# A change to a kernel

A Trainium2 kernel in raw Bass. Each change is traced through the code before it is run; then its result is given, and at the end why.

## The inputs

From the reference program:

~~~python
D_MODEL = 1024
BATCH = 1
SEQ = 256
DEPTH = 2
DEC_BATCH = 8
DEC_SEQ = 8
PAST_LEN = 1024
PAGE_SIZE = 128
N_A = DEPTH // 2
N_B = DEPTH - N_A
HEAD_DIM = 64
H_A = D_MODEL // HEAD_DIM
H_B = D_MODEL // HEAD_DIM
D_FF = ((8 * D_MODEL // 3 + 255) // 256) * 256
LORA_W = 64
LORA_A = 64
LORA_V = 32
LORA_G = 128
ATTN_BLOCK = 128
RMS_EPS = 1e-6
LNX_EPS = 64e-5
kernel_name = 'rwkv7_fox_yoco_macaron_step'
~~~

The reference program's inputs, by name, type and shape:

~~~text
x_prompt: float32 [1, 256, 1024]
x_sample: float32 [8, 8, 1024]
cache_k: float32 [80, 128, 16, 64]
cache_v: float32 [80, 128, 16, 64]
cache_logf: float32 [80, 128, 16]
state_wkv: float32 [1, 8, 16, 64, 64]
state_shift: float32 [1, 8, 1024]
page_table: int32 [8, 8]
ffn_norm: float32 [2, 2, 1024]
ffn_w_in: float32 [2, 2, 1024, 5632]
ffn_w_out: float32 [2, 2, 2816, 1024]
mix_norm: float32 [2, 1024]
rw_mu: float32 [1, 6, 1024]
rw_w_rkv: float32 [1, 3, 1024, 1024]
rw_w0: float32 [1, 1024]
rw_w1: float32 [1, 1024, 64]
rw_w2: float32 [1, 64, 1024]
rw_a0: float32 [1, 1024]
rw_a1: float32 [1, 1024, 64]
rw_a2: float32 [1, 64, 1024]
rw_v0: float32 [0, 1024]
rw_v1: float32 [0, 1024, 32]
rw_v2: float32 [0, 32, 1024]
rw_g1: float32 [1, 1024, 128]
rw_g2: float32 [1, 128, 1024]
rw_k_k: float32 [1, 1024]
rw_k_a: float32 [1, 1024]
rw_r_k: float32 [1, 16, 64]
rw_lnx_w: float32 [1, 1024]
rw_lnx_b: float32 [1, 1024]
rw_w_o: float32 [1, 1024, 1024]
kv_norm: float32 [1024]
w_kv: float32 [1024, 2048]
k_norm: float32 [64]
w_f: float32 [1024, 16]
b_f: float32 [16]
fox_w_q: float32 [1, 1024, 1024]
fox_q_norm: float32 [1, 64]
fox_w_o: float32 [1, 1024, 1024]
~~~

## The kernel

This version passes the check below. Parts that the changes do not touch are left out, as marked.

~~~python
from contextlib import ExitStack
import numpy as np
import concourse.bass as bass
from concourse import mybir
P = 128
D = 1024
DT = D // P
TP, BS, TS = 256, 8, 64
T = TP + TS
QS = TS // BS
H, HD = 16, 64
HP = H // 2
# ... lines 13 to 15 left out
PAGES = PAST // PAGE
C = 64
CHUNKS = T // C
# ... lines 19 to 25 left out
I32 = mybir.dt.int32
# ... lines 27 to 32 left out
def plan_tiles():
    first, owner = {}, []
    def add(name, n, who="d"):
        first[name] = len(owner)
        owner.extend(who * n if len(who) == 1 else who)
# ... lines 38 to 63 left out
    def inverse(n):
        for lv in levels(n):
            add(f"Z{n}_{lv}", 2, "a")
            if n and lv == 1:
                add(f"yc{n - 1}", 1, "a")
# ... lines 69 to 75 stand in the diff
                add(f"rep{n - 1}", 4)
    add("Ga0", 2)
# ... lines 78 to 82 left out
    for c in range(CHUNKS):
# ... lines 84 to 88 left out
        if n < CHUNKS:
            add(f"Gb{n}", 2)
            add(f"tokV{n}", 1, "a")
# ... lines 92 to 104 stand in the diff
        add(f"SS{p}", 2, "a")
        if p == 0:
# ... lines 107 to 169 left out
def levels(c):
    return [1, 2, 3, 4, 5] if c < CHUNKS - 1 else [1, 2]
def const_arrays():
    i = np.arange(P)
    head, tok = i // C, i % C
# ... lines 175 to 180 left out
    m["center"] = np.eye(P) - same / HD
    m["eye2"] = tok[:, None] == np.arange(C)[None, :]
# ... lines 183 to 192 stand in the diff
    chunk_mask[:, TP::QS] = 0
    m["chunk"] = chunk_mask
    seq_mask = np.ones((P, T))
# ... lines 196 to 221 left out
def build(nc, A, O):
    first, owner = plan_tiles()
# ... lines 224 to 227 left out
    freed = {"d": [0], "a": [0]}
# ... lines 229 to 241 left out
    with ExitStack() as ctx:
        def sb(name, shape, dt=F32):
            return ctx.enter_context(nc.sbuf_tensor(name, shape, dt))
        sems = {}
        def S(name):
            if name not in sems:
                sems[name] = ctx.enter_context(nc.semaphore(name))
            return sems[name]
# ... lines 250 to 252 left out
                nc.sbuf_tensor("arena", [P, 11 * TW], F32) as arena, nc.sbuf_tensor("extra", [P, 2048], F32) as extra:
# ... lines 254 to 264 left out
        ps = ctx.enter_context(nc.psum_tensor("ps", [P, 8, 512], F32))
# ... lines 266 to 274 left out
        def K(name):
            return const[:, at[name][0]:at[name][1]]
# ... lines 277 to 279 left out
        ident, ones, pair = K("ident"), K("ones"), K("pair")
# ... lines 281 to 313 left out
        tile_done = S("tile_done")
        dve_freed = S("dve_freed_bank")
        act_freed = S("act_freed_bank")
        def bank(t, n=512, rows_=P):
            return ps[0:rows_, t % 8, 0:n]
# ... lines 319 to 328 left out
        def part(s, hi):
            slot, k, _ = slabs[s]
# ... lines 331 to 344 left out
        def buf(j, n=1):
            if j < 5:
                x = xn_f[:, j * 512:(j + n) * 512]
            elif j < 21:
                x = ring[:, (j - 5) // 8, (j - 5) % 8 * 512:((j - 5) % 8 + n) * 512]
            else:
                x = extra[:, (j - 21) * 512:(j - 21 + n) * 512]
            return x.rearrange("p (m c) -> p m c", m=HP)
        X_, D_, W_ = (buf(j) for j in (0, 3, 4))
        Z_ = sb("Z", [P, 512])[:, :].rearrange("p (m c) -> p m c", m=HP)
        center_r = sb("center_r", [P, P], F32R)[:, :]
        def by_head(j, n):
            x = buf(j, n)
            return x.rearrange("p m c -> p (m c)").rearrange("p (h c) -> p h c", h=H)
# ... lines 359 to 372 stand in the diff
        halves_of = [slice(0, HD), slice(HD, P)]
        def S0_(b):
            return A_(6 + b % 2)[:, :, b // 2 * C:(b // 2 + 1) * C]
# ... lines 376 to 383 left out
        Bc, Kc, Vc = ([x[:, c] for c in range(CHUNKS)] for x in by_chunk)
# ... lines 385 to 398 left out
        V_BUFFERS = 11
# ... lines 400 to 409 left out
        def k_page_in(b, j):
            G = b * PAGES + j
            return S(f"k_page{G % K_BUFFERS}"), 16 * (G // K_BUFFERS + 1)
        def v_page_in(b, j):
            if b < BS - 1:
                G = b * PAGES + j
# ... lines 416 to 431 left out
        upto = Z_.rearrange("p m c -> p (m c)")[:, 0:P]
        FT_, LF = extra[0:H, 0:T], extra[0:H, T:2 * T]
        lw = [extra[0:H, (2 + j) * T:(3 + j) * T] for j in range(4)]
# ... lines 435 to 446 stand in the diff
        P_TURNED = [(out_bank + n) % 8 for n in (6, 7)]
# ... lines 448 to 453 left out
        def states_stored(eng):
            for j in range(3):
                eng.wait_ge(S(f"state_out{j}"), 16 * len(range(j, HP, 3)))
        block = ctx.enter_context(nc.Block())
        @block.sync
        def _(sp):
            free_at = [None] * SLOTS
            def load(slot, pieces, frees):
                if free_at[slot]:
                    sp.wait_ge(*free_at[slot])
                for dst, src in pieces:
                    sp.dma_start(dst, src).then_inc(S(f"slab{slot}"), 16)
# ... lines 466 to 475 left out
            def load_dense(name, G=None):
                for q in range(4):
                    s = first_slab[name] + q
                    load_slab(s, cols(dense[name], 0, DT, 256 * q, 256))
                    free_after(s, tile_done, tl(name, 2 * q + 1) + 1)
                    if G is not None:
                        group_page(G + q)
            def load_ffn(n, between=None, G=None):
# ... lines 484 to 542 left out
            def store_states(p):
                sp.wait_ge(act_freed, freed["a"][first[f"SS{p}"] + 2])
# ... lines 545 to 561 left out
            free_after(s, tile_done, first["wo"] + DT)
# ... lines 563 to 570 stand in the diff
            def load_k(b, j):
                G = b * PAGES + j
# ... lines 573 to 576 left out
            def load_v(b, j):
                if b == BS - 1:
                    sp.wait_ge(S("page_turned"), b * PAGES + j + 1)
                elif b * PAGES + j >= V_BUFFERS:
# ... lines 581 to 586 stand in the diff
            sp.wait_ge(S("k_grouped"), 16 * BS * PAGES)
            for q in range(2):
# ... lines 589 to 596 stand in the diff
            for j in range(4):
# ... lines 598 to 606 left out
            def keys(G0, G1):
                for G in range(G0, G1):
                    load_k(G // PAGES, G % PAGES)
# ... lines 610 to 626 left out
            for i in range(6):
                t, g, j = first["y"] + i, i % 3, i // 3
                sp.wait_ge(*((act_freed, freed["a"][t + 1]) if i % 2 else (dve_freed, freed["d"][t + 1])))
                dst = O["y_prompt"][0, g * P:(g + 1) * P] if g < 2 else O["y_sample"].rearrange("b t d -> (b t) d")
# ... lines 631 to 634 left out
        def _(pe):
            def begin(t):
                if t >= 8:
                    who = owner[t - 8]
                    pe.wait_ge({"d": dve_freed, "a": act_freed}[who], freed[who][t - 7])
            def end(mm):
                mm.then_inc(tile_done, 1)
# ... lines 642 to 648 left out
            def dve_done(t):
                pe.wait_ge(dve_freed, freed["d"][t + 1])
            def act_done(t):
                pe.wait_ge(act_freed, freed["a"][t + 1])
# ... lines 653 to 885 left out
            for k in range(DT):
                pe.wait_ge(S("gate_mixed"), k + 1)
# ... lines 888 to 902 stand in the diff
                    begin(t)
                    for w in waits:
                        w(hf)
                    for q in range(4):
                        mm = body(4 * hf + q, t % 8, q)
                    end(mm)
            def mmul(out, lhsT, rhs, start=True, stop=True):
                return pe.matmul(out, lhsT, rhs, start=start, stop=stop)
            def both(out, lhsT, rhs, start=True, stop=True):
                for pr in halves_of:
                    mm = pe.matmul(out(pr), lhsT(pr), rhs(pr), start=start, stop=stop)
                return mm
            def o(b_, q, n=C, off=0):
                return lambda pr: ps[pr, b_, q * n + off:q * n + off + C]
            def o_wide(b_, q):
                return lambda pr: ps[pr, b_, q * P:(q + 1) * P].rearrange("p (s c) -> p s c", s=2)
            def at_(x, p, c0=0):
                return lambda pr: x[pr, p, c0:c0 + C]
            def eye2(pr):
# ... lines 922 to 936 left out
            def tokens(name, src, c):
                t = first[f"tok{name}{c}"]
                begin(t)
                x = src.rearrange("p m c -> p (m c)")
                for j in range(4):
                    mm = pe.transpose(ps[:, t % 8, j * P:(j + 1) * P], x[:, j * P:(j + 1) * P], ident)
                end(mm)
# ... lines 944 to 953 left out
            def bonus_totals(c):
                t = first[f"bo{c}"]
                begin(t)
                pe.wait_ge(S("rk_ready"), c + 1)
                end(mmul(bank(t).rearrange("p (m c) -> p m c", m=HP), pair, chunk(bonus, c)))
# ... lines 959 to 966 left out
            def spread(c):
                pe.wait_ge(S("y_rn"), c + 1)
                for g in range(4):
# ... lines 970 to 972 left out
                    for j in range(2):
                        mm = mmul(ps[:, t % 8, j * C:(j + 1) * C], K(f"rep{j}")[r, :], rn_[r, :])
                    end(mm)
            def own_state(hf):
# ... lines 977 to 983 stand in the diff
                        for j in range(2):
                            cc, to = p * T + TP + (4 * g + j) * QS, q * P + g * C + j * QS
                            for e, pr in enumerate(halves_of):
# ... lines 987 to 991 left out
                                if (q, g, j) == (3, 1, 1):
                                    end(mm)
# ... lines 994 to 1025 stand in the diff
                for g in range(2):
                    for e in range(2):
                        r = slice(64 * e + 32 * g, 64 * e + 32 * g + 32)
# ... lines 1029 to 1061 left out
            for c in range(CHUNKS):
                n, two = c + 1, c % 2
                sample = n == CHUNKS
# ... lines 1065 to 1078 left out
                halves(f"X{c}", solve_rhs,
# ... lines 1080 to 1082 left out
                       dve_done(first[f"S{c - 1}"] + hf if c else first[f"G{'ab'[hf]}{c}"] + 1))
                if not sample:
# ... lines 1085 to 1091 stand in the diff
                        begin(t)
                        for q in range(4):
# ... lines 1094 to 1114 left out
                if not sample:
# ... lines 1116 to 1119 left out
                    halves(f"S{c}", lambda p, b_, q: heads(b_, q, lambda h_: BK_tok[two][:, h_, :],
                                                          lambda h_: UV[two][:, h_, :], p, True),
                           lambda hf: act_done(first[f"tokK{c}"]),
                           lambda hf: act_done(first[f"U{c}"] + hf))
                else:
# ... lines 1125 to 1138 stand in the diff
                    sample_values(p)
                sample_removals(p)
# ... lines 1141 to 1481 left out
        def _(act):
            def filled(t):
                act.wait_ge(tile_done, t + 1)
# ... lines 1485 to 1630 left out
            def copy_halves(name, dst):
                for hf in range(2):
                    filled(first[name] + hf)
                    act.activation(dst[:, 4 * hf:4 * hf + 4, :],
                                   bank(first[name] + hf, 256).rearrange("p (m c) -> p m c", m=4), ACT.Copy
                                   ).then_inc(act_freed, 1)
            def copy_tokens(name, to):
                t = first[name]
                filled(t)
                for i, rows_ in enumerate(halves_of):
                    x = ps[rows_, t % 8, :].rearrange("p (q e c) -> p q e c", q=4, e=2)
                    for e in range(2):
                        ins = act.activation(to(i, e), x[:, :, e, :], ACT.Copy)
                ins.then_inc(act_freed, 1)
            def own_half(dst):
                return lambda i, e: dst[halves_of[e], 2 * i + e:H:4, :]
            def other_half(dst):
                return lambda i, e: dst[halves_of[1 - e], 2 * i + e:H:4, :]
            def by_pair(dst):
                return lambda i, e: dst[halves_of[e], i:HP:2, :]
            def copy_removals(c):
                def bank_half(hf, e):
                    return ps[halves_of[1 - e], (first[f"U{c}"] + hf) % 8, 0:256].rearrange("p (m c) -> p m c", m=4)
                for hf in range(2):
                    filled(first[f"U{c}"] + hf)
                    for e in range(2):
                        ins = act.activation(UV[c % 2][halves_of[1 - e], 8 * hf + e:8 * hf + 8:2, :], bank_half(hf, e),
                                             ACT.Copy)
                    ins.then_inc(S("removals") if c == CHUNKS - 1 else act_freed, 1)
                if c == CHUNKS - 1:
                    for hf in range(2):
# ... lines 1662 to 1680 stand in the diff
                yc = bank(t).rearrange("p (m c) -> p m c", m=HP)
                act.activation(y_sq[c], yc, ACT.Square).then_inc(S("y_sq"), 1)
                act.activation(chunk(Yf, c), yc, ACT.Copy).then_inc(act_freed, 1)
            def deviation(c):
                filled(first[f"var{c}"])
                act.activation(rn_, bank(first[f"var{c}"], C), ACT.Sqrt, bias=eps_ln, scale=1.0 / HD
                               ).then_inc(act_freed, 1)
# ... lines 1688 to 1692 left out
            def wo_high(c):
                act.wait_ge(S("wo_raw"), c + 1)
                act.activation(chunk(AR_(3), c), chunk(Yf, c), ACT.Copy).then_inc(S("wo_hi"), 1)
            def own_state(hf):
                for e, pr in enumerate(halves_of):
                    t = first[f"own_state{hf}"] + e
                    filled(t)
                    for x, rows_ in enumerate(halves_of):
                        src = ps[rows_, t % 8, :].rearrange("p (y s x c) -> p s y x c", s=2, x=2, c=2 * QS)
                        dst = own_TY[pr, :, 4 * hf:4 * hf + 4, :].rearrange("p s m (g x c) -> p s (m g) x c", g=2, x=2)
                        ins = act.activation(dst[:, :, :, x, :], src[:, :, :, x, :], ACT.Copy)
# ... lines 1704 to 1722 stand in the diff
            for m in range(DT):
                filled(first["g2"] + m)
                act.activation(gf[:, m, :], bank(first["g2"] + m, T), ACT.Copy).then_inc(act_freed, 1)
# ... lines 1726 to 1753 stand in the diff
                if p >= 3:
                    act.wait_ge(S(f"state_out{p % 3}"), 16 * (p // 3))
                for g in range(2):
                    t = first[f"SS{p}"] + g
                    filled(t)
                    act.activation(state_out[p % 3][:, g * 256:(g + 1) * 256], bank(t, 256), ACT.Copy).then_inc(act_freed, 1)
# ... lines 1760 to 1771 left out
            act.wait_ge(dve_freed, freed["d"][first["wo"] + DT])
            act.activation(wf_hi, w_f, ACT.Copy).then_inc(S("wf_hi"), 1)
# ... lines 1774 to 1955 left out
        def _(dve):
            steps = [0]
            def link(ins):
                steps[0] += 1
                ins.then_inc(S("dve_step"), 1)
                dve.wait_ge(S("dve_step"), steps[0])
            def filled(t):
                dve.wait_ge(tile_done, t + 1)
            def free(ins, n=1):
                ins.then_inc(dve_freed, n)
            TT, TS_, STT, CP = dve.tensor_tensor, dve.tensor_scalar, dve.scalar_tensor_tensor, dve.tensor_copy
# ... lines 1967 to 2205 left out
            dve.wait_ge(dve_freed, freed["d"][first["kk_rep"] + DT])
            Ep, Em = A_(6), A_(9)
            r_k = par[:, row_of["rw_r_k"] // P, row_of["rw_r_k"] % P:row_of["rw_r_k"] % P + DT]
            def scan_inputs(cs):
                n = cs.stop - cs.start
# ... lines 2211 to 2267 stand in the diff
                              ).then_inc(S("D_ready"), 1)
            def bonus_out(c):
                t = first[f"bo{c}"]
                filled(t)
                free(TT(chunk(bonus, c), bank(t).rearrange("p (m c) -> p m c", m=HP), Vc[c], ALU.mult))
            def inverse_deviation(c):
                dve.wait_ge(act_freed, freed["a"][first[f"var{c}"] + 1])
                dve.reciprocal(rn_, rn_).then_inc(S("y_rn"), 1)
            def scaled(c):
# ... lines 2277 to 2281 left out
                dve.wait_ge(dve_freed, freed["d"][first[f"rep{c}"] + 4])
                dve.sem_inc(S("y_scaled"), 4)
# ... lines 2284 to 2289 stand in the diff
                dve.wait_ge(S("wo_hi"), c + 1)
                low(chunk(AR_(9), c), chunk(Yf, c), chunk(AR_(3), c)).then_inc(S("wo_split"), 1)
            def scale_states(hf):
                filled(first[f"own_state{hf}"] + 1)
                for j in range(2):
                    x = A_(6 + j)[:, 4 * hf:4 * hf + 4, 0:4 * C].rearrange("p m (g c) -> p m g c", c=C)
                    w = Ef[:, 4 * hf:4 * hf + 4, TP + QS * j + QS - 1:T:2 * QS].unsqueeze(3).to_broadcast([P, 4, 4, C])
# ... lines 2297 to 2333 stand in the diff
            inverse(0)
            for c in range(CHUNKS):
                n, two = c + 1, c % 2
                sample = n == CHUNKS
# ... lines 2338 to 2343 stand in the diff
                        hs = slice(4 * hf, 4 * hf + 4)
                        wc = Ef[:, hs, (c + 1) * C - 1:(c + 1) * C].to_broadcast([P, 4, C])
                        if c == 0:
                            free(TT(S_[n % 2][:, hs, :], four(t), wc, ALU.mult))
# ... lines 2348 to 2354 stand in the diff
                        filled(t)
                        hs = slice(4 * hf, 4 * hf + 4)
                        dve.wait_ge(act_freed, freed["a"][first[f"own_state{hf}"] + 2])
# ... lines 2358 to 2375 stand in the diff
                        for dst, src in ((B_last, Bc[n]), (K_last, Kc[n])):
# ... lines 2377 to 2383 stand in the diff
            inverse_deviation(CHUNKS - 1)
# ... lines 2385 to 2693 left out
            dve.wait_ge(dve_freed, freed["d"][first["down3"] + DT])
# ... lines 2695 to 2700 left out
        def _(pool):
# ... lines 2702 to 2708 left out
            pool.wait_ge(dve_freed, freed["d"][first["shift_out"] + 2])
            rows_sh = arena[0:BS + 1, 3 * TW:3 * TW + D]
            pool.dma_start(O["shift_prompt"].rearrange("n b d -> (n b) d"), rows_sh[0:1, :]).then_inc(S("shift_stored"), 16)
# ... lines 2712 to 2739 stand in the diff
                               W_[e * HD:(e + 1) * HD, :, :]).then_inc(S("wkv_prompt_out"), 16)
            pool.wait_ge(tile_done, first[f"Y{CHUNKS - 2}"] + 2)
            def masked(name, j, src, p):
                pool.tensor_tensor(BK[p % 2][:, j, :, :], src[:, p, :].unsqueeze(1).to_broadcast([P, 4, C]),
                                   K("quarter").unsqueeze(2).to_broadcast([P, 4, C]), ALU.mult).then_inc(S(name), 1)
            pool.wait_ge(act_freed, freed["a"][first[f"tokK{CHUNKS - 1}"] + 1])
            for p in range(HP):
                if p >= 2:
                    pool.wait_ge(tile_done, first[f"SS{p - 2}"] + 2)
                masked("K_masked", 1, K_sample, p)
                masked("B_masked", 0, B_sample, p)
            for name, src in (("v", v_tok), ("k", k_tok)):
                for g in range(3):
                    t = first[name + "_tok"] + 2 * g + 2
                    pool.wait_ge(*((dve_freed, freed["d"][t]) if name == "k" else (act_freed, freed["a"][t])))
                    if g < 2:
                        dst = O[name + "_prompt"][0, g * P:(g + 1) * P].rearrange("t h d -> t (h d)")
                    else:
                        dst = O[name + "_sample"].rearrange("b t h d -> (b t) (h d)")
                    pool.dma_start(dst, src[0:P if g < 2 else TS, g, :]).then_inc(S(name + "_stored"), 16)
# ... lines 2760 to 2834 left out
def kernel(**inputs):
# ... lines 2836 to 2846 left out
    for name, shape in _OUTS:
        O[name] = nc.dram_tensor("out_" + name, shape, F32, kind="ExternalOutput").ap()
# ... lines 2849 to 2851 left out
~~~

## The check

Each version is built for the chip and then run in the instruction-level simulator with its race detector on. The run must end, and the outputs must be finite and agree with the reference within bounds. A version can fail by a data race, a semaphore race, a deadlock, NaN or inf, wrong values, a read of memory that it has not written, or a refusal by the build. The simulator fills memory that was never written with NaN and refuses most reads of bytes that still belong to an earlier tile.

## Change 1, to the kernel above

~~~diff
--- before.py
+++ after.py
@@ -69,7 +69,13 @@
             if n == CHUNKS - 1:
                 add(f"own_state{lv - 1}", 2, "a")
                 add(f"tok{'BK'[lv - 1]}{n}", 1, "a")
+            elif n and lv in (2, 3):
+                add(f"tok{'BK'[lv - 2]}{n}", 1, "a")
+            elif n and lv > 3:
+                add(f"state_in{2 * n + lv - 6}", 1, "a")
             add(f"DD{n}_{lv}", 2)
+            if n and lv == 5:
+                add(f"bo{n - 1}", 1)
             if n and lv == 1:
                 add(f"var{n - 1}", 1, "a")
             if n and lv == 2:
@@ -92,13 +98,11 @@
             add(f"S{c}", 2)
         add(f"Y{c}", 2)
         if n < CHUNKS:
-            if n < CHUNKS - 1:
-                add(f"tokB{n}", 1, "a")
-                add(f"tokK{n}", 1, "a")
-            add(f"state_in{c}", 2)
             if n == CHUNKS - 1:
+                for b in range(BS - 2, BS):
+                    add(f"state_in{b}", 1, "a")
                 add("wkv_prompt", 2)
-            add(f"bo{c}", 1)
+                add(f"bo{c}", 1)
             inverse(n)
     c = CHUNKS - 1
     for p in range(HP):
@@ -183,10 +187,11 @@
     ch = np.arange(C)[None, :]
     for kind, seq in (("p", True), ("s", s // QS == ch // QS)):
         m["gram_" + kind] = np.concatenate([(s < ch) & seq, (s <= ch) & seq], 1)
-        m["first_" + kind] = (s + 1 == ch) & (ch % 2 == 1) & seq
-    for lv in range(1, 6):
+    half = np.arange(C // 2)[None, :]
+    m["first"] = s == 2 * half
+    for lv in range(1, 5):
         b = 2 ** lv
-        m[f"join{lv}"] = (s // (2 * b) == ch // (2 * b)) & (s // b % 2 == 0) & (ch // b % 2 == 1)
+        m[f"join{lv}"] = (s // (2 * b) == half // b) & (s // b % 2 == 1)
     m["later"] = i[:, None] > i[None, :]
     chunk_mask = np.ones((P, T))
     chunk_mask[:, 0:TP:C] = 0
@@ -359,14 +364,13 @@
         G = [by_head(5, 4), by_head(9, 4)]
         UV, BK_tok = [by_head(13, 2), by_head(1, 2)], [by_head(15, 2), by_head(17, 2)]
         K_sample, B_sample, U_sample = buf(15), buf(16), buf(1)
-        join_, DT_, S_ = [buf(19), buf(20)], [buf(21), buf(22)], [buf(23), buf(24)]
+        DT_, S_ = [buf(21), buf(22)], [buf(23), buf(24)]
         own_TY = G[1].rearrange("p h c -> p (h c)")[:, 0:1024].rearrange("p (s m c) -> p s m c", s=2, m=HP)
         own_T, own_Y = own_TY[:, 0, :, :], own_TY[:, 1, :, :]
         BK = [G[1].rearrange("p h c -> p (h c)")[:, (j + 2) * 512:(j + 3) * 512].rearrange(
             "p (e b i) -> p e b i", e=2, b=4) for j in range(2)]
         B_last, K_last = DT_[1], S_[1]
         state_out = [x.rearrange("p m c -> p (m c)") for x in (X_, Z_, D_)]
-        LR1 = [W_ if c else X_ for c in range(CHUNKS)]
         y_sq = [W_ if c == CHUNKS - 1 else X_ for c in range(CHUNKS)]
         rn_ = rs[:, 0:C]
         state_in = [slot_(2)[:, SLAB + j * D:SLAB + (j + 1) * D] for j in range(2)]
@@ -435,12 +439,14 @@
         nF = extra_r[:, 1664:2048]
         head_pick = extra_r[:, 608:608 + H]
         FIRST_CONST = at["ones"][1]
-        join_count, turn_count = {}, {}
+        turn_count = {}
         for c in range(CHUNKS):
             for lv in levels(c):
-                join_count[c, lv] = len(join_count)
-                if lv != levels(c)[-1]:
-                    turn_count[c, lv] = len(turn_count) + 1
+                if lv < 5:
+                    turn_count[c, lv] = 2 * len(turn_count) + 1
+        def even_blocks(x, lv):
+            return x[..., 0:C // 2] if lv == 5 else x.rearrange(
+                "p (g e b) -> p g e b" if len(x.shape) == 2 else "p m (g e b) -> p m g e b", e=2, b=2 ** lv)[..., 0, :]
         out_bank = first["fo"] % 8
         SCORES = [[(out_bank + 2 * j + n) % 8 for n in range(2)] for j in range(2)]
         FOX, OUT = (out_bank + 4) % 8, (out_bank + 5) % 8
@@ -563,8 +569,6 @@
             load_ffn(1, None, 32)
             load_dense("kk", 60)
             load_dense("vv", 0)
-            load_ffn(2)
-            load_dense("q")
             def page_of(b, j):
                 G = b * PAGES + j
                 return sp.value_load(pt_sb[0:1, G:G + 1], min_val=0, max_val=A["cache_k"].shape[0] - 1)
@@ -581,6 +585,10 @@
                     sp.wait_ge(S("v_page_free"), b * PAGES + j - V_BUFFERS + 1)
                 sp.dma_start(v_page(b, j), A["cache_v"][bass.ds(page_of(b, j), 1)].rearrange("a t h d -> (a t) (h d)")
                              ).then_inc(v_page_in(b, j)[0], 16)
+            for j in range(V_BUFFERS - PAGES):
+                load_v(1, j)
+            load_ffn(2)
+            load_dense("q")
             sp.wait_ge(tile_done, first["down2"] + DT)
             for j in range(PAGES):
                 load_v(0, j)
@@ -589,8 +597,6 @@
                 sp.wait_ge(tile_done, first["q"] + 2 * q + 2)
                 for j in range(4 * q, 4 * q + 4):
                     load_k(j // PAGES, j % PAGES)
-            for j in range(V_BUFFERS - PAGES):
-                load_v(1, j)
             for j in range(4, 8):
                 load_k(1, j)
             sp.wait_ge(tile_done, first["q"] + DT)
@@ -888,15 +894,14 @@
                 mm = pe.matmul(bank(t, T), g1[:, k, :], xn[:, k, :], start=(k == 0), stop=(k == DT - 1))
             end(mm)
             mixed_gemm("v", 2, 3)
-            def states_in(c):
-                for b in (2 * c, 2 * c + 1):
-                    t = first[f"state_in{c}"] + b % 2
-                    begin(t)
-                    pe.wait_ge(S(f"state_in{b % 2}"), 16 * (b // 2 + 1))
-                    for p in range(HP):
-                        mm = pe.transpose(ps[:, t % 8, p * HD:(p + 1) * HD],
-                                          state_in[b % 2][0:HD, p * P:(p + 1) * P], ident[0:HD, 0:HD])
-                    end(mm)
+            def states_in(b):
+                t = first[f"state_in{b}"]
+                begin(t)
+                pe.wait_ge(S(f"state_in{b % 2}"), 16 * (b // 2 + 1))
+                for p in range(HP):
+                    mm = pe.transpose(ps[:, t % 8, p * HD:(p + 1) * HD],
+                                      state_in[b % 2][0:HD, p * P:(p + 1) * P], ident[0:HD, 0:HD])
+                end(mm)
             def halves(name, body, *waits):
                 for hf in range(2):
                     t = first[name] + hf
@@ -977,7 +982,7 @@
                 t = first[f"own_state{hf}"]
                 for e in range(2):
                     begin(t + e)
-                dve_done(first[f"state_in{CHUNKS - 2}"] + 1)
+                act_done(first[f"state_in{BS - 1}"])
                 for q in range(4):
                     p = 4 * hf + q
                     for g in range(2):
@@ -994,32 +999,51 @@
             def own_pairs(pr, cc):
                 return own[pr, :, cc:cc + 3 * QS].rearrange("p s (x i) -> p s x i", i=QS)[:, :, 0::2, :]
             def inverse(c):
-                lvs = levels(c)
-                DT = DT_[c % 2]
-                for n_lv, lv in enumerate(lvs):
-                    join = join_[join_count[c, lv] % 2]
-                    halves(f"Z{c}_{lv}", lambda p, b_, q: both(o(b_, q), at_(join, p), at_(D_, p)),
-                           lambda hf: pe.wait_ge(S("join_ready"), join_count[c, lv] + 1),
-                           lambda hf: dve_done(first[f"DD{c}_{lvs[n_lv - 1]}"] + hf) if n_lv else
-                           pe.wait_ge(S("D_ready"), c + 1))
+                lvs, two = levels(c), c % 2
+                DT = DT_[two]
+                def narrow(b_, q, pr, rows_=HD):
+                    return ps[pr.start:pr.start + rows_, b_, q * 32:q * 32 + 32]
+                def removed(lv):
+                    def body(p, b_, q):
+                        for i, pr in enumerate(halves_of):
+                            out, d = narrow(b_, q, pr), even_blocks(D_[pr, p, :], lv)
+                            if lv < 5:
+                                out = out.rearrange("p (g b) -> p g b", b=2 ** lv)
+                            mm = pe.matmul(out, G[two][pr, 2 * p + 1 - i, 0:C], d, start=True, stop=True)
+                        return mm
+                    return body
+                def joined(p, b_, q):
+                    for pr in halves_of:
+                        mm = pe.matmul(narrow(b_, q, pr), DT[pr, p, :], Z_[pr, p, 0:32], start=True, stop=True)
+                    return mm
+                def joined_turned(p, b_, q):
+                    for pr in halves_of:
+                        mm = pe.matmul(narrow(b_, q, pr, 32), Z_[pr, p, 0:32], DT[pr, p, 32:C], start=True, stop=True)
+                    return mm
+                for lv in lvs:
+                    if lv == 1:
+                        pe.wait_ge(S("D_ready"), c + 1)
+                    halves(f"Z{c}_{lv}", removed(lv),
+                           lambda hf: dve_done(first[f"DD{c}_{lv - 1}"] + hf if lv > 1 else first[f"Gb{c}"] + 1))
                     if c and lv == 1:
                         centred(c - 1)
                     if c == CHUNKS - 1:
                         own_state(lv - 1)
                         pe.wait_ge(S("last_ready"), lv)
                         tokens("BK"[lv - 1], (B_last, K_last)[lv - 1], c)
-                    if n_lv:
-                        pe.wait_ge(S("DT_turned"), turn_count[c, lvs[n_lv - 1]])
-                    if lv != lvs[-1]:
-                        halves(f"DD{c}_{lv}", lambda p, b_, q: both(o(b_, q), at_(DT, p), at_(Z_, p)),
-                               lambda hf: act_done(first[f"Z{c}_{lv}"] + hf))
-                    else:
-                        halves(f"DD{c}_{lv}", lambda p, b_, q: both(o(b_, q), at_(Z_, p), at_(DT, p)),
-                               lambda hf: act_done(first[f"Z{c}_{lv}"] + hf))
+                    elif c and lv in (2, 3):
+                        tokens("BK"[lv - 2], (Bc, Kc)[lv - 2][c], c)
+                    elif c and lv > 3:
+                        states_in(2 * c + lv - 6)
+                    halves(f"DD{c}_{lv}", joined_turned if lv == 5 else joined,
+                           lambda hf: act_done(first[f"Z{c}_{lv}"] + hf),
+                           lambda hf: pe.wait_ge(S("DT_turned"), turn_count[c, lv - 1] + hf) if lv > 1 else None)
                     if c and lv == 1:
                         variance(c - 1)
                     if c and lv == 2:
                         spread(c - 1)
+                    if c and lv == 5:
+                        bonus_totals(c - 1)
             def sample_tokens(p, x, src):
                 t = first[f"SS{p}"]
                 uv = BK[p % 2][:, 1 - x]
@@ -1085,7 +1109,8 @@
                     grams("a", n)
                 halves(f"U{c}", lambda p, b_, q: both(o(b_, q), at_(DT_[two], p), at_(X_, p)),
                        lambda hf: act_done(first[f"X{c}"] + hf),
-                       lambda hf: dve_done(first[f"DD{c}_{levels(c)[-1]}"] + hf))
+                       lambda hf: pe.wait_ge(S("DT_turned"), turn_count[c, levels(c)[-1]] + hf) if sample else
+                       dve_done(first[f"DD{c}_{levels(c)[-1]}"] + hf))
                 def outputs_of_state():
                     for hf in range(2):
                         t = first[f"Y{c}"] + hf
@@ -1125,14 +1150,12 @@
                     sample_values(0)
                 outputs_of_chunk()
                 if not sample:
-                    if n < CHUNKS - 1:
-                        tokens("B", Bc[n], n)
-                        tokens("K", Kc[n], n)
-                    states_in(c)
                     if n == CHUNKS - 1:
+                        states_in(BS - 2)
+                        states_in(BS - 1)
                         halves("wkv_prompt", lambda p, b_, q: both(o(b_, q), at_(S_[n % 2], p), eye2),
                                lambda hf: dve_done(first[f"S{c}"] + hf))
-                    bonus_totals(c)
+                        bonus_totals(c)
                     inverse(n)
             for p in range(HP):
                 if p:
@@ -1662,19 +1685,19 @@
                         for e in range(2):
                             ins = act.activation(U_sample[halves_of[e], 4 * hf:4 * hf + 4, :], bank_half(hf, e), ACT.Copy)
                         ins.then_inc(act_freed, 1)
-            def copy_removal_products(c):
-                if c == 1:
-                    act.wait_ge(S("rk_ready"), 1)
-                elif c:
-                    act.wait_ge(S("join_ready"), join_count[c - 1, levels(c - 1)[-1]] + 1)
-                    act.wait_ge(S("DT_ready"), c)
+            def unit_blocks(c):
+                act.activation(DT_[c % 2], K("eye2").unsqueeze(1).to_broadcast([P, HP, C]), ACT.Copy
+                               ).then_inc(S("DT_unit"), 1)
+            def copy_removed(c, lv):
                 for hf in range(2):
-                    for e in range(2):
-                        act.wait_ge(dve_freed, freed["d"][first[f"G{'ab'[hf]}{c}"] + e + 1])
-                        pr = halves_of[1 - e]
-                        ins = act.activation(LR1[c][pr, 4 * hf:4 * hf + 4, :],
-                                             G[c % 2][pr, 8 * hf + e:8 * hf + 8:2, 0:C], ACT.Copy)
-                ins.then_inc(S("LR1_ready"), 1)
+                    t = first[f"Z{c}_{lv}"] + hf
+                    filled(t)
+                    act.activation(Z_[:, 4 * hf:4 * hf + 4, 0:32], bank(t, 128).rearrange("p (m c) -> p m c", m=4),
+                                   ACT.Copy).then_inc(act_freed, 1)
+            def copy_state(b):
+                t = first[f"state_in{b}"]
+                filled(t)
+                act.activation(S0_(b), bank(t).rearrange("p (m i) -> p m i", m=HP), ACT.Copy).then_inc(act_freed, 1)
             def centred(c):
                 t = first[f"yc{c}"]
                 filled(t)
@@ -1704,19 +1727,26 @@
                     ins.then_inc(act_freed, 1)
             def inverse(c):
                 for lv in levels(c):
-                    copy_halves(f"Z{c}_{lv}", Z_)
+                    copy_removed(c, lv)
                     if c and lv == 1:
                         centred(c - 1)
                     if c == CHUNKS - 1:
                         own_state(lv - 1)
                         copy_tokens(f"tok{'BK'[lv - 1]}{c}", by_pair((B_sample, K_sample)[lv - 1]))
+                    elif c and lv == 2:
+                        copy_tokens(f"tokB{c}", other_half(BK_tok[c % 2]))
+                    elif c and lv == 3:
+                        copy_tokens(f"tokK{c}", own_half(BK_tok[c % 2]))
+                    elif c and lv > 3:
+                        copy_state(2 * c + lv - 6)
                     if c and lv == 1:
                         deviation(c - 1)
                     if c and lv == 4:
                         affine(c - 1, 0, 4)
                     if c and lv == 5:
                         affine(c - 1, 4)
-            copy_removal_products(0)
+            unit_blocks(0)
+            unit_blocks(1)
             copy_tokens("tokB0", other_half(BK_tok[0]))
             copy_tokens("tokK0", own_half(BK_tok[0]))
             copy_tokens("tokV0", own_half(UV[0]))
@@ -1726,28 +1756,27 @@
             inverse(0)
             for c in range(CHUNKS):
                 n = c + 1
-                if c == 0:
-                    act.wait_ge(S("join_ready"), join_count[0, levels(0)[-1]] + 1)
                 copy_halves(f"X{c}", X_)
                 copy_removals(c)
+                if c + 2 < CHUNKS:
+                    unit_blocks(c + 2)
                 if c == CHUNKS - 1:
                     affine(c - 1)
                 if n < CHUNKS:
-                    copy_removal_products(n)
                     copy_tokens(f"tokV{n}", own_half(UV[n % 2]))
                     for hf in range(2):
                         filled(first[f"Y{c}"] + hf)
                         act.activation(chunk(AR_(3), c)[:, 4 * hf:4 * hf + 4, :],
                                        bank(first[f"Y{c}"] + hf, 256).rearrange("p (m c) -> p m c", m=4), ACT.Copy
                                        ).then_inc(S("y_hi"), 1)
-                    if n < CHUNKS - 1:
-                        copy_tokens(f"tokB{n}", other_half(BK_tok[n % 2]))
-                        copy_tokens(f"tokK{n}", own_half(BK_tok[n % 2]))
                     if c:
                         wo_high(c - 1)
+                    if n == CHUNKS - 1:
+                        copy_state(BS - 2)
+                        copy_state(BS - 1)
                     inverse(n)
                 if n == CHUNKS - 1:
-                    filled(first[f"state_in{c}"] + 1)
+                    filled(first[f"state_in{BS - 1}"])
                     hi(first_slab["wo"])
             act.wait_ge(S("wkv_prompt_out"), 32)
             for p in range(HP):
@@ -2211,57 +2240,64 @@
                 v = {nm: x[:, :, cs] for nm, x in dict(A=Af, R=Rf, a=aa, E=Ef, Em=Em, Ep=Ep, bo=bonus).items()}
                 v["B"], v["K"] = Bc[cs.start // C], Kc[cs.start // C]
                 rk = r_k.unsqueeze(2).to_broadcast([P, DT, n])
-                def keys():
+                def removed_keys():
                     link(TT(v["A"], v["A"], v["K"], ALU.mult))
+                def scaled_keys():
                     link(TT(v["K"], v["K"], v["B"], ALU.mult))
                 def removal():
                     link(TT(v["B"], v["A"], v["a"], ALU.mult))
+                def removal_decayed():
                     link(TT(v["B"], v["B"], v["Em"], ALU.mult))
                 def bonuses():
                     link(TT(v["bo"], v["R"], v["K"], ALU.mult))
+                def bonuses_scaled():
                     TT(v["bo"], v["bo"], rk, ALU.mult).then_inc(S("rk_ready"), 1)
-                def decayed():
+                def removed_decayed():
                     link(STT(v["A"], v["A"], -1.0, v["Ep"], ALU.mult, ALU.mult))
-                    TT(v["K"], v["K"], v["Em"], ALU.mult)
+                def keys_decayed():
+                    link(TT(v["K"], v["K"], v["Em"], ALU.mult))
                 def receptance():
                     link(TT(v["R"], v["R"], v["E"], ALU.mult))
                     dve.sem_inc(S("scan_in"), 1)
-                return [keys, removal, bonuses, decayed, receptance]
-            keys, removal, bonuses, decayed, receptance = scan_inputs(slice(0, C))
+                return {1: [removed_keys, scaled_keys], 2: [removal], 3: [removal_decayed, bonuses],
+                        4: [bonuses_scaled, removed_decayed], 5: [keys_decayed, receptance]}
+            steps_0 = scan_inputs(slice(0, C))
             dve.wait_ge(S("k_scale"), DT)
             dve.wait_ge(act_freed, freed["a"][tl("r", DT - 1) + 1])
-            keys()
+            for step in steps_0[1]:
+                step()
             dve.wait_ge(S("decays"), 3)
-            removal()
+            for step in (*steps_0[2], steps_0[3][0]):
+                step()
             lo(first_slab["v"] + 2)
             lo(first_slab["v"] + 3)
             v_out(1)
             filled(first["g1"])
             TT(W_, Rf[:, :, 0:C], Kc[0], ALU.mult)
-            decayed()
-            receptance()
+            for step in (steps_0[4][1], *steps_0[5]):
+                step()
             v_out(2)
             v_out(3)
             def four(t, n=C):
                 return bank(t, 4 * n).rearrange("p (q c) -> p q c", q=4)
             def over(x, n=4):
-                return x.unsqueeze(1).to_broadcast([P, n, x.shape[1]])
+                return x.unsqueeze(1).to_broadcast([x.shape[0], n, x.shape[1]])
             def masked(c, mask):
+                dve.wait_ge(S("DT_unit"), c + 1)
                 for j in range(4):
                     hf, e = j // 2, j % 2
-                    t = first[f"G{'ab'[hf]}{c}"] + e
+                    t, pr = first[f"G{'ab'[hf]}{c}"] + e, halves_of[1 - e]
                     filled(t)
+                    ins = dve.copy_predicated(DT_[c % 2][pr, 4 * hf:4 * hf + 4, 1:C:2], over(K("first")[pr, :]).bitcast(I32),
+                                              four(t, P)[pr, :, 1:C:2])
+                    if j == 3:
+                        ins.then_inc(S("DT_ready"), 1)
                     free(TT(G[c % 2][:, 8 * hf + e:8 * hf + 8:2, :], four(t, P), over(K(mask)), ALU.mult))
             def copied(name, dst):
                 for hf in range(2):
                     t = first[name] + hf
                     filled(t)
                     free(CP(dst[:, 4 * hf:4 * hf + 4, :], four(t)))
-            def first_blocks(c):
-                kind = "s" if c == CHUNKS - 1 else "p"
-                dve.wait_ge(S("LR1_ready"), c + 1)
-                link(TT(DT_[c % 2], LR1[c], over(K("first_" + kind), HP), ALU.mult))
-                TT(DT_[c % 2], DT_[c % 2], over(K("eye2"), HP), ALU.add).then_inc(S("DT_ready"), 1)
             def diagonal(c):
                 dve.wait_ge(S("DT_ready"), c + 1)
                 dve.transpose(D_.rearrange("p m c -> p (m c)"), DT_[c % 2].rearrange("p m c -> p (m c)")
@@ -2284,6 +2320,7 @@
             def gated(c):
                 y = chunk(Yf, c)
                 dve.wait_ge(S("y_affine"), DT * c + DT)
+                dve.wait_ge(dve_freed, freed["d"][first[f"bo{c}"] + 1])
                 link(TT(y, y, chunk(bonus, c), ALU.add))
                 TT(y, y, chunk(gf, c), ALU.mult).then_inc(S("wo_raw"), 1)
             def wo_low(c):
@@ -2297,37 +2334,43 @@
                     TT(x, x, w, ALU.mult).then_inc(S("S0_scaled"), 1)
             def inverse(c):
                 lvs = levels(c)
-                following = scan_inputs(slice((c + 1) * C, (c + 2) * C)) if c + 1 < CHUNKS else []
+                following = scan_inputs(slice((c + 1) * C, (c + 2) * C)) if c + 1 < CHUNKS else {}
+                DT2 = DT_[c % 2]
                 dve.wait_ge(S("D_ready"), c + 1)
                 for lv in lvs:
-                    last = lv == lvs[-1]
-                    dst = DT_[c % 2] if last else D_
                     for hf in range(2):
-                        t = first[f"DD{c}_{lv}"] + hf
+                        t, hs = first[f"DD{c}_{lv}"] + hf, slice(4 * hf, 4 * hf + 4)
                         filled(t)
-                        hs = slice(4 * hf, 4 * hf + 4)
-                        free(TT(dst[:, hs, :], four(t), dst[:, hs, :], ALU.add))
-                    dve.wait_ge(dve_freed, freed["d"][first[f"DD{c}_{lv}"] + 2])
-                    if not last:
-                        dve.transpose(DT_[c % 2].rearrange("p m c -> p (m c)"), D_.rearrange("p m c -> p (m c)")
-                                      ).then_inc(S("DT_turned"), 1)
-                    if following:
-                        following[lv - 1]()
+                        if lv == 5:
+                            for r0 in (0, HD):
+                                rows_ = slice(r0, r0 + 32)
+                                ins = CP(DT2[rows_, hs, 32:C], ps[rows_, t % 8, 0:P].rearrange("p (q c) -> p q c", q=4))
+                            free(ins)
+                            continue
+                        link(dve.copy_predicated(
+                            even_blocks(D_[:, hs, :], lv),
+                            over(K(f"join{lv}")).bitcast(I32).rearrange("p q (g b) -> p q g b", b=2 ** lv),
+                            bank(t, P).rearrange("p (q g b) -> p q g b", q=4, b=2 ** lv)))
+                        dve.sem_inc(dve_freed, 1)
+                        dve.transpose(DT2[:, hs, :].rearrange("p m c -> p (m c)"),
+                                      D_[:, hs, :].rearrange("p m c -> p (m c)")).then_inc(S("DT_turned"), 1)
                     if c and lv == 1:
                         inverse_deviation(c - 1)
+                    for step in following.get(lv, ()):
+                        step()
                     if c and lv == 2:
                         scaled(c - 1)
                     if c == CHUNKS - 1:
                         scale_states(lv - 1)
-                    if c >= 2 and lv == 2:
+                    if c >= 2 and lv == (2 if c == CHUNKS - 1 else 4):
                         wo_low(c - 2)
                 if c == 1:
                     dve.wait_ge(act_freed, freed["a"][first["g2"] + DT])
                 if c and c < CHUNKS - 1:
+                    bonus_out(c - 1)
                     gated(c - 1)
             link(CP(center_r, K("center")))
             masked(0, "gram_p")
-            first_blocks(0)
             TT(bonus[:, :, 0:C], W_, r_k.unsqueeze(2).to_broadcast([P, DT, C]), ALU.mult
                ).then_inc(S("rk_ready"), 1)
             diagonal(0)
@@ -2338,6 +2381,7 @@
                 kind = "s" if n == CHUNKS - 1 else "p"
                 if not sample:
                     masked(n, "gram_" + kind)
+                    diagonal(n)
                     for hf in range(2):
                         t = first[f"S{c}"] + hf
                         filled(t)
@@ -2348,7 +2392,6 @@
                         else:
                             link(TT(S_[n % 2][:, hs, :], four(t), S_[two][:, hs, :], ALU.add))
                             free(TT(S_[n % 2][:, hs, :], S_[n % 2][:, hs, :], wc, ALU.mult))
-                    first_blocks(n)
                 if sample:
                     for hf in range(2):
                         t = first[f"Y{c}"] + hf
@@ -2358,18 +2401,12 @@
                         free(TT(chunk(Yf, c)[:, hs, :], four(t), own_Y[:, hs, :], ALU.add))
                     lo(first_slab["wo"])
                 else:
-                    diagonal(n)
                     for hf in range(2):
                         hs = slice(4 * hf, 4 * hf + 4)
                         dve.wait_ge(S("y_hi"), 2 * c + hf + 1)
                         free(TT(chunk(AR_(9), c)[:, hs, :], four(first[f"Y{c}"] + hf),
                                 chunk(AR_(3), c)[:, hs, :].bitcast(F32), ALU.subtract))
-                    for b in (2 * c, 2 * c + 1):
-                        t = first[f"state_in{c}"] + b % 2
-                        filled(t)
-                        free(CP(S0_(b), bank(t).rearrange("p (m i) -> p m i", m=HP)))
                     if n == CHUNKS - 1:
-                        dve.wait_ge(S("join_ready"), join_count[n, levels(n)[-1]] + 1)
                         copied("wkv_prompt", W_)
                         filled(first[f"Y{c}"] + 1)
                         wl = Ef[:, :, TP + QS - 1:T:QS].unsqueeze(3).to_broadcast([P, HP, BS, QS])
@@ -2377,7 +2414,7 @@
                             TT(dst.rearrange("p m (b q) -> p m b q", b=BS),
                                src.rearrange("p m (b q) -> p m b q", b=BS), wl, ALU.mult
                                ).then_inc(S("last_ready"), 1)
-                    bonus_out(c)
+                        bonus_out(c)
                     inverse(n)
             bonus_out(CHUNKS - 1)
             gated(CHUNKS - 2)
@@ -2712,28 +2749,15 @@
             pool.dma_start(O["shift_sample"].rearrange("n b d -> (n b) d"), rows_sh[1:BS + 1, :]).then_inc(S("shift_stored"), 16)
             def state_in_(b):
                 if b >= 2:
-                    pool.wait_ge(tile_done, first[f"state_in{b // 2 - 1}"] + b % 2 + 1)
+                    pool.wait_ge(tile_done, first[f"state_in{b - 2}"] + 1)
                 pool.dma_start(state_in[b % 2][0:HD, :].rearrange("p (g j) -> p g j", g=H),
                                A["state_wkv"][0, b].rearrange("g i j -> i g j")).then_inc(S(f"state_in{b % 2}"), 16)
             pool.wait_ge(tile_done, tl("v", DT - 1) + 1)
             state_in_(0)
             state_in_(1)
-            def joins(c, lvs):
-                pool.wait_ge(S("LR1_ready"), c + 1)
-                for lv in lvs:
-                    k = join_count[c, lv]
-                    if k >= 2:
-                        before = next(x for x in join_count if join_count[x] == k - 2)
-                        pool.wait_ge(tile_done, first[f"Z{before[0]}_{before[1]}"] + 2)
-                    pool.tensor_tensor(join_[k % 2], LR1[c], K(f"join{lv}").unsqueeze(1).to_broadcast([P, HP, C]),
-                                       ALU.mult).then_inc(S("join_ready"), 1)
-            for c in range(CHUNKS):
-                joins(c, levels(c)[:2])
-                if c:
-                    if c < CHUNKS - 1:
-                        state_in_(2 * c)
-                        state_in_(2 * c + 1)
-                joins(c, levels(c)[2:])
+            for c in range(1, CHUNKS - 1):
+                state_in_(2 * c)
+                state_in_(2 * c + 1)
             pool.wait_ge(dve_freed, freed["d"][first["wkv_prompt"] + 2])
             for e in range(2):
                 pool.dma_start(O["wkv_prompt"][0, 0].rearrange("(m e) i j -> e i m j", e=2)[e],
~~~

### Trace

1. Hunks in order.
   - `plan_tiles`: for n=1..3 the tokB/tokK tiles move to levels 2 and 3, state_in tiles become one per batch (owner "a") at levels 4 and 5, and bo{n-1} follows DD at level 5. For n=4, state_in6/7 and bo3 stay outside the inverse.
   - Constants: `first` and `join1..4` become 32 wide.
   - Buffers: `join_` and `LR1` go. `turn_count` counts by 2, and `even_blocks` is new.
   - SP: three `load_v(1, j)` calls move ahead of `load_ffn(2)`.
   - PE: `states_in(b)`, a new `inverse` with 32-column outputs, and a new U wait.
   - ACT: `unit_blocks`, `copy_removed` and `copy_state`.
   - DVE: scan steps split; `masked` fills DT_; `copy_predicated` joins; per-half transposes; `bonus_out` moves.
   - Pool: joins removed; state loads wait per batch.

2. Tile order. T=320 and C=64 give CHUNKS=5. `2 * n + lv - 6` gives 0,1 for n=1, then 2,3 and 4,5; 6 and 7 come from `range(BS - 2, BS)`. PE at n=1, level 4 issues Z, state_in0, DD; at level 5 it issues Z, state_in1, DD, bo0. The plan has the same order. At n=4 PE issues state_in6, state_in7, wkv_prompt, bo3, also as planned.

3. Owner counts. ACT at level 1 does Z, yc, (own_state, tok), var. At levels 2 and 3 it does Z, tok; at 4 and 5, Z, state. These match the "a" tiles. DVE frees DD1, DD2, rep (in `scaled`), DD3 to DD5, then bo by `bonus_out(c - 1)` after the loop. For c=4, `bonus_out(3)` runs before `inverse(4)`. Counts agree.

4. Algebra of the join. The old form masked L before Z = L·D. Does the unmasked G spoil D? At level 1, b=2: the columns of Z come from even blocks of a block-diagonal D, so rows outside the partner block are extra. The product D·Z keeps each row inside its own block, and the predicate `(s // (2 * b) == half // b) & (s // b % 2 == 1)` writes only partner rows. Those D entries were zero, so copying equals adding. Packed column g*b+r has half//b=g, matching `even_blocks`.

5. Head indexing. The removed code took rows `halves_of[1 - e]` from G index 8hf+e+2k. With i=1-e that is 2p+1-i, as in `G[two][pr, 2 * p + 1 - i, 0:C]`. Correct.

6. Level 5. `joined_turned` contracts over all 64 rows, and Z has non-zero rows 0..31. Do they leak? They meet `DT[pr, p, 32:C]` on rows 0..31, which is zero until this level: eye2 and the pairs stay within 32-blocks, and the VectorE transpose works on separate 32×32 blocks, as the Trainium skill's VectorE page says. So no leak. Output is M=32 on partitions 0..31 and 64..95, and DVE copies exactly those rows. Start partitions 0 and 64 are legal.

7. First blocks. `first` is s == 2*half and the target columns are `1:C:2`, so s+1 = ch with ch odd, as before. Shapes are [64,4,32] for output, mask and PSUM data. Only one tensor input is in PSUM, and all start in the same quadrant. For samples QS=8, pairs never cross a sequence, so dropping `seq` there is harmless. Levels 1 and 2 reach blocks of 8.

8. DT_turned. The first entry is 1, waits are 1+hf, and each level adds two increments. (0,4) is 7/8, (1,1) is 9/10, and (4,2) is 2·17+1=35, with waits 35/36. Increments total 4·4·2+2·2=36. U4 waits for the last. Level 1 waits for D_ready, whose transpose follows DT_ready.

9. RAW/WAR on D_, DT_ and Z_.
   - `link(dve.copy_predicated(...))` waits for completion before `sem_inc(dve_freed, 1)` and before the transpose reads D_.
   - PE Z of the next level only reads D_ beside that transpose.
   - DT2[hs] is overwritten after `filled(DD + hf)`, so its readers have ended.
   - ACT rewrites a half of Z_ only after the next Z tile, which waited for that half of DD to be consumed.
   - `diagonal(n)` writes D_ after DVE saw DD5, hence after Z5.

10. DT_unit. Increments are 1 and 2 at the start, then 3, 4, 5 after `copy_removals(0..2)`. `masked(n)` waits n+1. `unit_blocks(c + 2)` follows filled U{c}, the last PE read of DT_[c%2]. B_last=DT_[1] is written after filled(Y3+1), behind U3. The first two `unit_blocks` calls have no wait of their own; DT_ is `extra` columns 0..1023. Earlier users of `extra` and preceding ACT lines are left out, so this stays a risk.

11. Freed buffers. X_ and W_ no longer hold LR1. Was a wait needed on W_ for `copied("wkv_prompt", W_)`? Its former readers were Pool's join and DVE's `first_blocks`, which are gone; the remaining earlier printed use is DVE's bonus product. X_ is rewritten by `centred` behind filled U, and by X behind var.

12. State path. Pool loads b≥2 after tile state_in{b-2}, which read the same buffer. `copy_state` writes A_(6) chunk b//2; Ep of that chunk was consumed by linked `removed_decayed` in an earlier inverse. `own_state` waits for `act_done(state_in7)`. ACT's `filled(state_in7)` precedes `hi(wo)`.

13. Scan steps. Chunk 0 runs A*K, K*B, B=A*a, B*Em, W_=R*K, A*-Ep, K*Em, R*E: the old order. Later chunks read K for the bonus at level 3 and decay K at level 5. rk_ready n+1 comes at level 4 of inverse(n), before any wait for it.

14. Cycles. Does `gated(c - 1)` close a loop? It waits for y_affine from ACT levels 4 and 5, which need `scaled` at DVE level 2 and the state tiles; Pool's DMAs need only earlier tiles. bo{c-1} needs rk_ready ≥ c, already given. `wo_low(c - 2)` needs `wo_high(c - 2)`, issued by ACT before inverse(c). No loop. `gated` now also waits for bo, covering its read of `bonus`.

15. SP loads. PAGES=8 and V_BUFFERS=11, so G=8..10 take no `v_page_free` wait and run earlier than down2 and q. Where `v_page` puts buffers 8..10 is left out; a race there can be neither shown nor dismissed.

16. Constant sizes. Each new mask is 32 wide and read 32 wide. `FIRST_CONST` is unchanged in form; its uses are unseen.

17. Weighing. The printed algebra, counts and waits all close. The riskiest new access is the transpose into DT2 beside PE's DD reads, closed by `filled(t)` and `turn_count[c, lv - 1] + hf`. The remaining doubt is a race from the earlier V-page loads or the unwaited `unit_blocks`. The forecast is a pass.

Verdict before the run: it passes the check (chance of passing: 76 in 100).

### Result

The version passed the check. It also gave the right result on a Trainium2 chip.

## Why change 1 passed

A near version failed with a data race:

~~~text
RaceCondition: Single-core race (core 0)
READ(arena) without proper synchronization with prior op WRITE(arena) which is DVE instruction #387, but this READ is only synchronized with DVE instructions through #386.
Prior Instruction I-15022 : DVE TensorTensor wait:S[tile_done]>=194 out=[dt.float32@arena_set+2560:[[28160, 128], [320, 8], [1, 64]]] in=[dt.float32@ps_set+512:[[4096, 128], [1, 512]], dt.float32@arena_set+12800:[[28160, 128], [1, 512]]] op=AluOpType.mult  update:S[dve_freed_bank]++1
[cut]
~~~

From that version to this one (the hunks that bear on the fault; 11 others are left out):

~~~diff
--- before.py
+++ after.py
@@ -2320,4 +2321,5 @@
                 y = chunk(Yf, c)
                 dve.wait_ge(S("y_affine"), DT * c + DT)
+                dve.wait_ge(dve_freed, freed["d"][first[f"bo{c}"] + 1])
                 link(TT(y, y, chunk(bonus, c), ALU.add))
                 TT(y, y, chunk(gf, c), ALU.mult).then_inc(S("wo_raw"), 1)
~~~

The easiest break is the new adjacency on VectorE. The old kernel called `bonus_out(c)` before `inverse(c + 1)`, whose `gated(c)` came at its end, with many links and a wait on `freed["d"][first[f"DD{c}_{lv}"] + 2]` between them.

The change puts `bonus_out(c - 1)` directly before `gated(c - 1)`. The first writes `chunk(bonus, c)`; the second reads it in `link(TT(y, y, chunk(bonus, c), ALU.add))`. `y_affine` comes from ScalarE and does not report that write. The line `dve.wait_ge(dve_freed, freed["d"][first[f"bo{c}"] + 1])` does, because the write itself increments `dve_freed`.

The near version lacked that line. Its message names a DVE TensorTensor with a PSUM and an arena input, `mult`, an [8, 64] arena output and `dve_freed_bank`++1, which is the form of `bonus_out`. The READ is synchronized only through #386, one short of #387. It is likely the add in `gated`, since the message does not name the reader.

The deciding rule is on the VectorE page of the Trainium skill, and the message reports a breach of it: the DRAIN does not make a same-engine read-after-write safe. The near version on a chip: not run.

The trace in hindsight. The forecast was right. Step 14 decided it: `gated` "now also waits for bo, covering its read of `bonus`", though step 17 ranked another access as riskiest.

Step 12 is false in "`copy_state` writes A_(6) chunk b//2": `S0_` uses `A_(6 + b % 2)`, so odd b writes A_(7). Its "in an earlier inverse" also fails for chunk 0, consumed in `steps_0` before `inverse(0)`.

Step 13 is false in "rk_ready n+1 comes at level 4 of inverse(n)": chunk 0 gives 1 and inverse(0) gives 2, so the value is n+2; the waits still hold.

Steps 10, 15 and 16 rested partly on left-out lines. The pass settles the `unit_blocks` and early V-page doubts for the simulator, and the chip run gave the right result.

To carry over. When a move places a VectorE write directly before a VectorE read of the same bytes, look for a wait on a semaphore count that includes that write; queue order does not cover it, nor does a wait on another engine's progress that does not itself depend on the write.
